# A change to a kernel

A Trainium2 kernel in raw Bass for eight cores. Each change is traced through the code before it is run; then its result is given, and at the end why.

## The inputs

From the reference program:

~~~python
D_MODEL = 1024
BATCH = 8
SEQ = 4096
DEPTH = 1
DEC_BATCH = 2
DEC_SEQ = 8192
GRID_W = 64
MIX_WIDTH = D_MODEL
ATTN_WIDTH = MIX_WIDTH // 2
FOURIER_WIDTH = MIX_WIDTH - ATTN_WIDTH
HEAD_DIM = 64
N_Q_HEADS = ATTN_WIDTH // HEAD_DIM
N_KV_HEADS = 2
GQA_GROUP = N_Q_HEADS // N_KV_HEADS
KV_WIDTH = N_KV_HEADS * HEAD_DIM
N_FOURIER_GROUPS = 4
FOURIER_GROUP_DIM = FOURIER_WIDTH // N_FOURIER_GROUPS
ROPE_THETA = 10000.0
Q_BLOCK = 128
EPS = 1e-6
SPLITS = [ATTN_WIDTH,
          ATTN_WIDTH + KV_WIDTH,
          ATTN_WIDTH + 2 * KV_WIDTH,
          2 * ATTN_WIDTH + 2 * KV_WIDTH,
          2 * ATTN_WIDTH + 2 * KV_WIDTH + FOURIER_WIDTH]
IN_WIDTH = 2 * ATTN_WIDTH + 2 * KV_WIDTH + 2 * FOURIER_WIDTH
def setup_inputs(seed: int = 0) -> dict:
    key = jax.random.key(seed)
    ks = jax.random.split(key, 10)
    f32 = jnp.float32
    x_prompt = jax.random.normal(ks[0], (BATCH, SEQ, D_MODEL), f32)
    x_sample = jax.random.normal(ks[1], (DEC_BATCH, DEC_SEQ, D_MODEL), f32)
    ln_w = 1.0 + 0.02 * jax.random.normal(ks[2], (DEPTH, D_MODEL), f32)
    w_in = jax.random.normal(ks[3], (DEPTH, D_MODEL, IN_WIDTH), f32) * D_MODEL ** -0.5
    q_norm = 1.0 + 0.02 * jax.random.normal(ks[4], (DEPTH, HEAD_DIM), f32)
    k_norm = 1.0 + 0.02 * jax.random.normal(ks[5], (DEPTH, HEAD_DIM), f32)
    w_fourier = jax.random.normal(ks[6], (DEPTH, N_FOURIER_GROUPS, FOURIER_GROUP_DIM, FOURIER_GROUP_DIM), f32) * FOURIER_GROUP_DIM ** -0.5
    b_fourier = 0.02 * jax.random.normal(ks[7], (DEPTH, N_FOURIER_GROUPS, FOURIER_GROUP_DIM), f32)
    w_out = jax.random.normal(ks[8], (DEPTH, MIX_WIDTH, D_MODEL), f32) * MIX_WIDTH ** -0.5
    final_norm = 1.0 + 0.02 * jax.random.normal(ks[9], (D_MODEL,), f32)
    return {"x_prompt": x_prompt, "x_sample": x_sample, "ln_w": ln_w, "w_in": w_in,
            "q_norm": q_norm, "k_norm": k_norm, "w_fourier": w_fourier, "b_fourier": b_fourier,
            "w_out": w_out, "final_norm": final_norm}
~~~

## The kernel

This version passes the check below. Parts that the changes do not touch are left out, as marked.

~~~python
import contextlib
import numpy as np
import ml_dtypes
import concourse.bass as bass
import concourse.mybir as mybir
from concourse.bass_utils import run_bass_kernel_spmd
F32 = mybir.dt.float32
BF16 = mybir.dt.bfloat16
AF = mybir.ActivationFunctionType
ALU = mybir.AluOpType
AX = mybir.AxisListType
bf = ml_dtypes.bfloat16
D = 1024
INW = 2304
EPS = 1e-6
N_CORES = 8
def rope_tab(tok):
    tok = np.asarray(tok)
    row = (tok // 64).astype(np.float32)
    col = (tok % 64).astype(np.float32)
    inv = (np.float32(10000.0) ** (-np.arange(0, 32, 2, dtype=np.float32) / np.float32(32))).astype(np.float32)
    ang = np.concatenate([row[..., None] * inv, col[..., None] * inv], axis=-1).astype(np.float32)
    return np.concatenate([np.cos(ang), np.sin(ang)], axis=-1).astype(np.float32)
def pair(J, c):
    return (0, J // 2) if c == 0 else (c, J - c)
def chunk_cols(J, c):
    a, b = pair(J, c)
    n = 128 // J
    if c:
        return [(a + m * J, ri) for m in range(n) for ri in (0, 1)]
    cols = [(0, 0), (64, 0)]
    for k in [m * J for m in range(1, n)] + [b + m * J for m in range(n)]:
        if k < 64:
            cols += [(k, 0), (k, 1)]
    return cols
def stage1_cols(J, chunks):
    p = np.arange(128)
    out = []
    for c in chunks:
        for k1, ri in chunk_cols(J, c):
            a = 2 * np.pi * p * k1 / 128.0
            out.append(-np.sin(a) if ri else np.cos(a))
    return np.stack(out, 1) / np.sqrt(128.0)
def stage2_mat(J, c, tiles):
    S = 128 * J
    j = np.asarray(tiles, np.int64)
    cols = chunk_cols(J, c)
    out = np.zeros((len(cols), J, 2, 2, 128))
    for t, jt in enumerate(pair(J, c)):
        for p in range(128):
            k = J * p + jt
            th = 2 * np.pi * ((j * k) % S) / S
            for ci, (k1, ri) in enumerate(cols):
                if k1 == k % 128:
                    s = 1.0
                elif (128 - k1) % 128 == k % 128:
                    s = -1.0
                else:
                    continue
                if ri == 0:
                    out[ci, :, 0, t, p] = np.cos(th)
                    out[ci, :, 1, t, p] = -np.sin(th)
                else:
                    out[ci, :, 0, t, p] = s * np.sin(th)
                    out[ci, :, 1, t, p] = s * np.cos(th)
    out = out.reshape(2, 128, 512) / np.sqrt(J)
    return out.transpose(1, 0, 2)
def cs_mats():
    c = np.arange(128)
    a = 2 * np.pi * np.outer(c, c) / 128.0
    return (np.cos(a) / np.sqrt(128.0)).astype(np.float32), (np.sin(a) / np.sqrt(128.0)).astype(np.float32)
NP, NS, NT, NOWN = 32, 64, 96, 48
NC_P, NCH = 16, 24
def is_p(T):
    return T < NP
def nkt(C):
    return NP if C < NC_P else NS
SIZES = (2, 2)
S_BASE = (0, SIZES[0])
ACC = sum(SIZES)
BG = list(range(ACC + 1, 8))
UNITS = [(C, hp, kt) for C in range(NCH) for hp in range(4) for kt in range(nkt(C))]
GROUPS = []
_k = 0
while _k < len(UNITS):
    _n = SIZES[len(GROUPS) % 2]
    GROUPS.append(UNITS[_k:_k + _n])
    _k += _n
NG = len(GROUPS)
GROUP_OF = {u: i for i, g in enumerate(GROUPS) for u in g}
COST = {"tr": 450, "kv": 870, "u": 865, "y1": 216, "kt": 110, "q": 865, "qt": 220, "ga": 865, "gf": 870,
        "fx": 432, "fo": 436, "yt": 220, "out": 865}
def pass1(lo, hi):
    first = [("st", lo), ("st", lo + 1), ("h", lo), ("st", lo + 2), ("h", lo + 1), ("tr", lo)]
    its = []
    for T in range(lo, hi):
        it = []
        if T % 2 == 0:
            it.append(("rk", T // 2))
        if T + 3 < hi:
            it.append(("st", T + 3))
        if T + 2 < hi:
            it.append(("h", T + 2))
        if T + 1 < hi:
            it.append(("tr", T + 1))
        it += [("kv", T), ("u", T, 0), ("u", T, 1)]
        K = T // 2
        if T % 2 and T - lo >= 3:
            it.append(("kt", K - 1))
        if T > lo:
            it.append(("y1", T - 1))
        if T % 2:
            it.append(("kq", K))
        elif T > lo:
            it.append(("kn", K - 1))
        its.append(it)
    K = (hi - 1) // 2
    last = [("y1", hi - 1), ("kn", K), ("kt", K)]
    return first, its, last
def pre_chunk(C):
    A = 2 * C
    return [("q", A, 0), ("q", A, 1), ("q", A + 1, 0), ("q", A + 1, 1)]
def window(C):
    B, N = 2 * (C - 1), 2 * (C + 1)
    prev, nxt = C > 0, C + 1 < NCH
    out = []
    def add(cond, *es):
        if cond:
            out.extend(es)
    add(C == 0, ("wc", 16), ("wc", 17), ("wc", 18), ("wc", 19), ("ga", 0, 0), ("ga", 0, 1), ("ga", 1, 0), ("ga", 1, 1))
    add(nxt, ("rq", N), ("rq", N + 1))
    add(True, ("yl", C))
    add(prev, ("yt", B))
    add(True, ("gf", C, 0, 0), ("gf", C, 0, 1))
    add(prev, ("yt", B + 1))
    add(True, ("gf", C, 1, 0), ("gf", C, 1, 1))
    add(nxt, ("hl", C + 1))
    add(True, ("fx", C, 0))
    add(prev, ("out", B, 0, 0), ("out", B, 0, 1))
    add(True, ("fx", C, 1))
    add(prev, ("out", B, 1, 0), ("out", B, 1, 1))
    add(True, ("fo", C, 0))
    add(prev, ("os", B))
    add(nxt, ("q", N, 0), ("q", N, 1))
    add(True, ("fx", C, 2))
    add(prev, ("of", B), ("out", B + 1, 0, 0), ("out", B + 1, 0, 1))
    add(nxt, ("qn", N))
    add(True, ("fx", C, 3))
    add(prev, ("out", B + 1, 1, 0), ("out", B + 1, 1, 1))
    add(True, ("fo", C, 1))
    add(prev, ("os", B + 1))
    add(nxt, ("q", N + 1, 0), ("q", N + 1, 1), ("ga", N, 0), ("ga", N, 1), ("qt", N))
    add(prev, ("of", B + 1))
    add(nxt, ("qn", N + 1), ("ga", N + 1, 0), ("ga", N + 1, 1), ("qt", N + 1))
    if C == 0:
        k = 20
        late = []
        for i, x in enumerate(out):
            late.append(x)
            if i > 12 and k < 28 and x[0] not in ("u", "q", "ga", "gf", "out"):
                late.append(("wc", k))
                k += 1
        out = late
        assert k == 28
    return out
def tail(C):
    B = 2 * C
    return [("yt", B), ("yt", B + 1), ("out", B, 0, 0), ("out", B, 0, 1), ("out", B, 1, 0), ("out", B, 1, 1), ("os", B),
            ("out", B + 1, 0, 0), ("out", B + 1, 0, 1), ("of", B), ("out", B + 1, 1, 0), ("out", B + 1, 1, 1), ("os", B + 1), ("of", B + 1)]
def cost(x):
    return COST.get(x[0], 0)
def merge(main, side):
    def frac(xs):
        tot = float(sum(cost(x) for x in xs)) or 1.0
        c, out = 0.0, []
        for x in xs:
            second = x[0] in ("u", "q", "ga", "gf", "out") and x[-1] == 1
            out.append((out[-1][0] if second else c / tot, x))
            c += cost(x)
        return out
    both = [(f, 0, n, x) for n, (f, x) in enumerate(frac(main))] + [(f, 1, n, x) for n, (f, x) in enumerate(frac(side))]
    both.sort()
    return [x for _, _, _, x in both]
def make_plan():
    plan = []
    first, its, last = pass1(0, NP)
    plan += first[:3] + [("wc", k) for k in range(8)] + first[3:]
    for T, it in enumerate(its):
        plan += it
        if 16 <= T < 24:
            plan.append(("wc", 8 + T - 16))
        if T == 2:
            plan.append(("hl", 0))
        if T == 20:
            plan += [("rq", 0), ("rq", 1)]
        if T == 26:
            plan += [("q", 0, 0), ("q", 0, 1)]
        if T == 27:
            plan += [("q", 1, 0), ("q", 1, 1), ("qn", 0)]
        if T == 28:
            plan += [("qn", 1)]
        if T == 30:
            plan += [("qt", 0), ("qt", 1)]
    plan += last
    side_first, side_its, side_last = pass1(NP, NT)
    side = side_first + [x for it in side_its for x in it] + side_last
    total = float(sum(cost(x) for x in side))
    sides = [[] for _ in range(NC_P)]
    c, w = 0.0, 0
    for x in side:
        if not (x[0] == "u" and x[2] == 1):
            w = min(NC_P - 1, int(c / total * (NC_P - 0.2)))
        sides[w].append(x)
        c += cost(x)
    bg = []
    for C in range(NCH):
        m = merge(window(C), sides[C]) if C < NC_P else window(C)
        lo, hi = GROUP_OF[C, 0, 0], GROUP_OF[C, 3, nkt(C) - 1]
        tot = float(sum(cost(x) for x in m))
        c, span = 0.0, hi - lo - 6
        at = {}
        for x in m:
            at.setdefault(lo + 3 + int(c / tot * span), []).append(x)
            c += cost(x)
        bg.append(at)
    for i in range(NG):
        plan.append(("A", i))
        for at in bg:
            plan += at.get(i, [])
    plan += tail(NCH - 1)
    return plan
def place_loads(plan, slots):
    first, last = {}, {}
    for n, x in enumerate(plan):
        if x[0] == "st":
            first["x", x[1]] = n
        elif x[0] == "h":
            last["x", x[1]] = n
        elif x[0] == "wc":
            first["w", x[1]] = last["w", x[1]] = n
        elif x[0] == "out" and x[2] == 0 and x[3] == 0:
            first["r", x[1]] = n
        elif x[0] == "of":
            last["r", x[1]] = n
    free = [(-1, s) for s in range(slots)]
    holder = [None] * slots
    at, slot, before = {}, {}, {}
# ... lines 248 to 255 left out
    out = [("xl", k) for k in at.get(-1, [])]
    for n, x in enumerate(plan):
        out.append(x)
        out += [("xl", k) for k in at.get(n, [])]
    return out, slot, before
NX = 4
PLAN, XSLOT, XBEFORE = place_loads(make_plan(), NX)
XVAL, STORED = {}, {}
# ... lines 264 to 273 left out
BANK, BEFORE, LAST_USE = {}, {}, {}
_n, _banks = 0, list(range(8))
for _x in PLAN:
    if _x[0] == "A" and len(_banks) == 8:
        PRE_USE = dict(LAST_USE)
# ... lines 279 to 291 left out
GATE = {}
# ... lines 293 to 297 left out
GATE_SEQ = {n: k for k, n in GATE.items()}
SEQ_OF_C = {}
# ... lines 300 to 316 left out
        return "gs", GATE[use] + 1
    if k == "fx":
        return "xT", 4 * use[1] + use[2] + 1
    if k == "fo":
        return "fo", 2 * (2 * use[1] + use[2]) + 2
    if k == "yt":
        return "yTa", use[1] + 1
    return "ra", 2 * use[1] + use[2] + 1
def build():
    nc = bass.Bass("TRN2", target_bir_lowering=False)
    def din(name, shape, dt=F32):
        return nc.dram_tensor(name, list(shape), dt, kind="ExternalInput").ap()
    xp_d, xs_d = din("xp", [NP, 128, D]), din("xs", [NS, 128, D])
    ln_w = din("ln_w", [D])
    w_in = din("w_in", [D, INW])
    q_norm = din("q_norm", [64])
    k_norm = din("k_norm", [64])
    w_f = din("w_f", [4, 128, 128])
    b_f = din("b_f", [4, 128])
    w_out = din("w_out", [D, D])
    fnorm = din("fnorm", [D])
    rk_d = din("rk", [NT // 2, 128, 2, 64])
    fm_d = din("fm", [128, 160], BF16)
    mt_d = din("mt", [NCH, 128, 2, 512], BF16)
    cc_d = din("cc", [128, 128])
    sc_d = din("sc", [128, 128])
    yp_d = nc.dram_tensor("yp", [NP, 128, D], F32, kind="ExternalOutput").ap()
    yo_d = nc.dram_tensor("yo", [16, 128, D], F32, kind="ExternalOutput").ap()
    hts = nc.dram_tensor("hts", [NOWN, 128, D], BF16, kind="Internal").ap()
    ysp = nc.dram_tensor("ysp", [128, NP, 512], BF16, kind="Internal").ap()
    yss = nc.dram_tensor("yss", [32, NS, 512], BF16, kind="Internal").ap()
    st = contextlib.ExitStack()
    ARENA_BYTES = 207 * 1024
    arena = st.enter_context(nc.sbuf_tensor("arena", [128, ARENA_BYTES // 4], F32))
    psum = st.enter_context(nc.psum_tensor("psum", [128, 4096], F32))
    off = [0]
    def get(shape, dt):
        n = int(np.prod(shape))
        size = (n * (4 if dt == F32 else 2) + 31) // 32 * 32
        a = arena[:, off[0] // 4:(off[0] + size) // 4]
        off[0] += size
        assert off[0] <= ARENA_BYTES, off[0]
        if dt != F32:
            a = a.bitcast(dt)
        a = a[:, 0:n]
        if len(shape) == 2:
            a = a.rearrange("p (a b) -> p a b", b=shape[1])
        elif len(shape) == 3:
            a = a.rearrange("p (a b c) -> p a b c", b=shape[1], c=shape[2])
        return a
    names = ("consts_in ident_ones ident nh vones qc_mm qc wc st sq1 ms rs h trm hT kvm kx vx um ue ym ye "
             "ksq kss kms krs kn kr ktm kT qzero qm qx qsq qss qms qrs qn qr qtm qT gam th gs gfm fxm xT fom fo "
             "qk ex pv rc y ytm yTa om ra bn osq oss oms ors yo").split()
    S = {n: st.enter_context(nc.semaphore(n)) for n in names}
    for n, k in (("x_in", NX), ("stored", NX), ("hs", 3), ("hl", 1), ("rk_in", 2), ("rq_in", 2), ("yw", 2), ("yl", 2)):
        for i in range(k):
            S[n, i] = st.enter_context(nc.semaphore("%s%d" % (n, i)))
    ident = get((128,), BF16)
    fm = get((160,), BF16)
    lnw_col = get((8,), F32)
    gq = get((64,), F32)
    gk = get((64,), F32)
    bfc = get((4,), F32)
    fn_bc = get((D,), F32)
    qc = get((4, 2, 128), BF16)
    nhalf = get((8,), F32)
    wkv = get((8, 256), BF16)
    wu = get((8, 512), BF16)
    wqa = get((8, 1024), BF16)
    wgf = get((8, 512), BF16)
    wo = get((8, 1024), BF16)
    kT = {0: get((NP * 128,), BF16), 1: get((NS * 128,), BF16)}
    vx = {0: get((NP, 2, 65), BF16), 1: get((NS, 2, 65), BF16)}
    xb = [get((D,), F32) for _ in range(NX)]
    hb = [get((D,), BF16) for _ in range(2)]
    hT = [get((8, 128), BF16) for _ in range(3)]
    stt_ = [get((16,), F32) for _ in range(4)]
    kxf = [get((256,), F32) for _ in range(2)]
    ksq = get((256,), F32)
    kta, ktb = get((128,), F32), get((128,), F32)
    kb = [get((256,), BF16) for _ in range(2)]
    kst = [get((12,), F32) for _ in range(2)]
    rkt = [get((2, 64), F32) for _ in range(2)]
    ub = [get((512,), BF16) for _ in range(2)]
    yb = [get((512,), BF16) for _ in range(2)]
    hTc = get((2, 8, 128), BF16)
    qxf = [get((512,), F32) for _ in range(2)]
    qsq = get((512,), F32)
    qta, qtb = get((256,), F32), get((256,), F32)
    qb = [get((512,), BF16) for _ in range(2)]
    qst = [get((24,), F32) for _ in range(2)]
    rqt = [get((64,), F32) for _ in range(2)]
    qT = [get((4, 512), BF16) for _ in range(2)]
    sga = [get((2, 512), BF16) for _ in range(2)]
    sgf = get((4, 256), BF16)
    th = get((512,), F32)
    pT = [get((512 * max(SIZES),), BF16) for _ in range(3)]
    yb2 = get((2, 512), BF16)
    yTa = get((4, 256), BF16)
    yTf = [get((4, 256), BF16) for _ in range(2)]
    mtb = [get((2, 512), BF16) for _ in range(2)]
    y1b = [get((2, 512), BF16) for _ in range(2)]
    xT = [get((512,), BF16) for _ in range(4)]
    rcp = get((4,), F32)
    ost = [get((16,), F32) for _ in range(2)]
    cc_t, sc_t = qsq[:, 0:128], qsq[:, 128:256]
    wf_t = qxf[0].rearrange("p (g d) -> p g d", g=4)
    def bank(i, n=1):
        return psum[:, 512 * i:512 * (i + n)]
    def acc(t, ab):
        return bank(ACC)[:, (t * 2 + ab) * 65:(t * 2 + ab + 1) * 65]
    def job(T):
        return 0 if T < NP else 1
    def x_tile(T):
        return xp_d[T] if T < NP else xs_d[T - NP]
    CONSTS = 16 * 11
    def pe(e):
        def free(use):
            b = BEFORE[use]
            if b is not None:
                e.wait_ge(S[freed(b)[0]], freed(b)[1])
            return bank(BANK[use])
        def scores(i):
            g = GROUPS[i]
            if i < 2:
                for b in range(S_BASE[i], S_BASE[i] + SIZES[i]):
                    if PRE_USE.get(b) is not None:
                        e.wait_ge(S[freed(PRE_USE[b])[0]], freed(PRE_USE[b])[1])
            else:
                e.wait_ge(S["ex"], i - 1)
            for n, (C, hp, kt) in enumerate(g):
                jb = 0 if C < NC_P else 1
                if hp == 0 and kt == 0:
                    e.wait_ge(S["qT"], 2 * C + 2)
                    e.wait_ge(S["kT"], (NP if jb == 0 else NT) // 2)
                ins = e.matmul(bank(S_BASE[i % 2] + n), kT[jb][:, kt * 128:(kt + 1) * 128], qT[C % 2][:, hp, :], start=True, stop=True)
            ins.then_inc(S["qk"], 1)
        def values(i):
            g = GROUPS[i]
            e.wait_ge(S["ex"], i + 1)
            for n, (C, hp, kt) in enumerate(g):
                jb = 0 if C < NC_P else 1
                if kt == 0:
                    H = 4 * C + hp
                    if H:
                        e.wait_ge(S["y"], H)
                    if hp == 0:
                        e.wait_ge(S["vx"], NP if jb == 0 else NT)
                    if H == 0 and PRE_USE.get(ACC) is not None:
                        e.wait_ge(S[freed(PRE_USE[ACC])[0]], freed(PRE_USE[ACC])[1])
                for t in range(2):
                    for ab in range(2):
                        o = n * 512 + ab * 256 + t * 128
                        ins = e.matmul(acc(t, ab), pT[i % 3][:, o:o + 128], vx[jb][:, kt, ab, :],
                                       start=(kt == 0 and t == 0 and ab == 0), stop=(kt == nkt(C) - 1), skip_group_check=True)
            ins.then_inc(S["pv"], 1)
        e.wait_ge(S["consts_in"], CONSTS)
        for g in range(4):
            for ri, cst in enumerate((cc_t, sc_t)):
                e.matmul(bank(g * 2 + ri)[:, 0:128], cst, wf_t[:, g, :], start=True, stop=True).then_inc(S["qc_mm"], 1)
        e.wait_ge(S["qc"], 8)
        e.wait_ge(S["ident"], 1)
        scored = 0
        for x in PLAN:
            k = x[0]
            if k == "A":
                i = x[1]
                while scored <= min(i + 2, NG - 1):
                    scores(scored)
                    scored += 1
                values(i)
            elif k == "tr":
                T = x[1]
                e.wait_ge(S["h"], T + 1)
                ps = free(x).bitcast(BF16)
                for kc in range(8):
                    ins = e.transpose(ps[:, kc * 128:(kc + 1) * 128], hb[T % 2][:, kc * 128:(kc + 1) * 128], ident)
                ins.then_inc(S["trm"], 1)
            elif k == "kv":
                T = x[1]
                e.wait_ge(S["hT"], T + 1)
                e.wait_ge(S["wc"], 8)
                ps = free(x)
                for kc in range(8):
                    ins = e.matmul(ps[:, 0:256], hT[T % 3][:, kc, :], wkv[:, kc, :], start=(kc == 0), stop=(kc == 7))
                ins.then_inc(S["kvm"], 1)
            elif k == "u":
                T, part = x[1:]
                ps = free(x[:2]) if part == 0 else bank(BANK[x[:2]])
                for kc in range(4 * part, 4 * part + 4):
                    ins = e.matmul(ps, hT[T % 3][:, kc, :], wu[:, kc, :], start=(kc == 0), stop=(kc == 7))
                if part == 1:
                    ins.then_inc(S["um"], 1)
            elif k == "y1":
                T = x[1]
                e.wait_ge(S["ue"], T + 1)
                ps = free(x)
                if T < NP:
                    e.matmul(ps, fm[:, 0:128], ub[T % 2], start=True, stop=True).then_inc(S["ym"], 1)
                else:
                    e.matmul(ps[0:32, :], fm[:, 128:160], ub[T % 2], start=True, stop=True).then_inc(S["ym"], 1)
            elif k == "kt":
                K = x[1]
                e.wait_ge(S["kr"], 6 * (K + 1))
                ps = free(x).bitcast(BF16)
                for tl in range(2):
                    ins = e.transpose(ps[:, tl * 128:(tl + 1) * 128], kb[K % 2][:, tl * 128:(tl + 1) * 128], ident)
                ins.then_inc(S["ktm"], 1)
            elif k == "q":
                A, part = x[1:]
                C, t = A // 2, A % 2
                ps = free(x[:2]) if part == 0 else bank(BANK[x[:2]])
                if part == 0:
                    e.wait_ge(S["hl", 0], 16 * (C + 1))
                    e.wait_ge(S["wc"], 16)
                for kc in range(4 * part, 4 * part + 4):
                    ins = e.matmul(ps, hTc[:, t, kc, :], wqa[:, kc, 0:512], start=(kc == 0), stop=(kc == 7))
                if part == 1:
                    ins.then_inc(S["qm"], 1)
            elif k == "qt":
                A = x[1]
                e.wait_ge(S["qr"], 6 * (A + 1))
                ps = free(x).bitcast(BF16)
                for hp in range(4):
                    ins = e.transpose(ps[:, hp * 128:(hp + 1) * 128], qb[A % 2][:, hp * 128:(hp + 1) * 128], ident)
                ins.then_inc(S["qtm"], 1)
            elif k == "ga":
                A, part = x[1:]
                ps = free(x[:2]) if part == 0 else bank(BANK[x[:2]])
                if part == 0:
                    e.wait_ge(S["hl", 0], 16 * (A // 2 + 1))
                for kc in range(4 * part, 4 * part + 4):
                    ins = e.matmul(ps, hTc[:, A % 2, kc, :], wqa[:, kc, 512:1024], start=(kc == 0), stop=(kc == 7))
                if part == 1:
                    ins.then_inc(S["gam"], 1)
            elif k == "gf":
                C, f, part = x[1:]
                ps = free(x[:3]) if part == 0 else bank(BANK[x[:3]])
                if part == 0:
                    e.wait_ge(S["hl", 0], 16 * (C + 1))
                    e.wait_ge(S["wc"], 20)
                fc = 2 * f + part
                for kc in range(8):
                    ins = e.matmul(ps[:, part * 256:(part + 1) * 256], wgf[:, kc, fc * 128:(fc + 1) * 128], hTc[:, :, kc, :],
                                   start=(kc == 0), stop=(kc == 7))
                if part == 1:
                    ins.then_inc(S["gfm"], 1)
            elif k == "fx":
                C, g = x[1:]
                if g == 0:
                    e.wait_ge(S["yl", C % 2], 32 * (C // 2 + 1))
                ps = free(x)
                for b in range(2):
                    ins = e.matmul(ps, y1b[C % 2][:, b, g * 128:(g + 1) * 128], mtb[C % 2][:, b, :], start=(b == 0), stop=(b == 1))
                ins.then_inc(S["fxm"], 1)
            elif k == "fo":
                C, f = x[1:]
                e.wait_ge(S["xT"], 4 * C + 2 * f + 2)
                ps = free(x)
                for gg in range(2):
                    g = 2 * f + gg
                    for ri in range(2):
                        ins = e.matmul(ps[:, gg * 256:(gg + 1) * 256], qc[:, g, ri, :], xT[g][:, ri * 256:(ri + 1) * 256],
                                       start=(ri == 0), stop=(ri == 1))
                ins.then_inc(S["fom"], 1)
            elif k == "yt":
                B = x[1]
                e.wait_ge(S["y"], 4 * (B // 2 + 1))
                ps = free(x).bitcast(BF16)
                for c4 in range(4):
                    ins = e.transpose(ps[:, c4 * 128:(c4 + 1) * 128], yb2[:, B % 2, c4 * 128:(c4 + 1) * 128], ident)
                ins.then_inc(S["ytm"], 1)
            elif k == "out":
                B, half, part = x[1:]
                C, t = B // 2, B % 2
                ps = free(x[:3]) if part == 0 else bank(BANK[x[:3]])
                if part == 0:
                    e.wait_ge(S["yTa"], B + 1)
                    e.wait_ge(S["wc"], 28)
                    src = yTa
                else:
                    e.wait_ge(S["fo"], 4 * C + 4)
                    src = yTf[C % 2]
                for c4 in range(4):
                    ins = e.matmul(ps, src[:, c4, t * 128:(t + 1) * 128], wo[:, 4 * part + c4, half * 512:(half + 1) * 512],
                                   start=(part == 0 and c4 == 0), stop=(part == 1 and c4 == 3))
                if part == 1:
                    ins.then_inc(S["om"], 1)
    def act(e):
        for x in PLAN:
            k = x[0]
            if k == "A":
                i = x[1]
                g = GROUPS[i]
                e.wait_ge(S["qk"], i + 1)
                if i >= 3:
                    e.wait_ge(S["pv"], i - 2)
                elif i == 0:
                    e.wait_ge(S["st"], NP)
                e.activation(pT[i % 3][:, 0:512 * len(g)], bank(S_BASE[i % 2], len(g)), AF.Exp, scale=0.125).then_inc(S["ex"], 1)
            elif k == "st" and x[1] < NP:
                T = x[1]
                e.wait_ge(S["x_in", XSLOT["x", T]], XVAL["x", T])
                if T >= 1:
                    e.wait_ge(S["st"], T)
                if T >= 4:
                    e.wait_ge(S["rs"], T - 3)
                e.activation(pT[0][:, 0:1024], xb[XSLOT["x", T]], AF.Square, accum_out=stt_[T % 4][:, 0:1]).then_inc(S["st"], 1)
            elif k == "kv" and x[1] < NP:
                T = x[1]
                K = T // 2
                ps = bank(BANK[x])
                e.wait_ge(S["kvm"], T + 1)
                if K >= 2:
                    e.wait_ge(S["kr"], 6 * (K - 1))
                e.activation(kxf[K % 2][:, (T % 2) * 128:(T % 2 + 1) * 128], ps[:, 0:128], AF.Copy).then_inc(S["kx"], 1)
                e.activation(vx[0][:, T, :, 0:64], ps[:, 128:256].rearrange("p (a d) -> p a d", a=2), AF.Copy).then_inc(S["vx"], 1)
            elif k == "u" and x[2] == 1 and x[1] < NP:
                T = x[1]
                e.wait_ge(S["um"], T + 1)
                if T >= 2:
                    e.wait_ge(S["ym"], T - 1)
                e.activation(ub[T % 2], bank(BANK[x[:2]]), AF.Copy).then_inc(S["ue"], 1)
            elif k == "y1" and x[1] < NP:
                T = x[1]
                e.wait_ge(S["ym"], T + 1)
                if T >= 2:
                    e.wait_ge(S["yw", T % 2], 16 * (T // 2))
                e.activation(yb[T % 2], bank(BANK[x]), AF.Copy).then_inc(S["ye"], 1)
            elif k == "ga" and x[2] == 1:
                A = x[1]
                n = GATE[x[:2]]
                e.wait_ge(S["gam"], A + 1)
                if n >= 1:
                    e.wait_ge(S["gs"], n)
                e.activation(th, bank(BANK[x[:2]]), AF.Tanh, scale=0.5).then_inc(S["th"], 1)
            elif k == "gf" and x[3] == 1:
                C, f = x[1:3]
                n = GATE[x[:3]]
                e.wait_ge(S["gfm"], 2 * C + f + 1)
                if n >= 1:
                    e.wait_ge(S["gs"], n)
                e.activation(th, bank(BANK[x[:3]]), AF.Tanh, scale=0.5).then_inc(S["th"], 1)
    def dve(e):
        e.wait_ge(S["consts_in"], CONSTS)
        for g in range(4):
            for ri in range(2):
                e.wait_ge(S["qc_mm"], g * 2 + ri + 1)
                e.tensor_copy(qc[:, g, ri, :], bank(g * 2 + ri)[:, 0:128]).then_inc(S["qc"], 1)
        def finalize(C, hp):
            H = 4 * C + hp
            e.wait_ge(S["pv"], GROUP_OF[C, hp, nkt(C) - 1] + 1)
            if H:
                e.wait_ge(S["y"], H)
            a4 = bank(ACC)[:, 0:260].rearrange("p (n d) -> p n d", d=65)
            e.reciprocal(rcp, a4[:, :, 64]).then_inc(S["rc"], 1)
            e.wait_ge(S["rc"], H + 1)
            if hp == 0:
                e.wait_ge(S["gs"], GATE["ga", 2 * C + 1] + 1)
                if C:
                    e.wait_ge(S["ytm"], 2 * C)
            for t in range(2):
                for ab in range(2):
                    c0 = ab * 256 + hp * 64
                    ins = e.scalar_tensor_tensor(yb2[:, t, c0:c0 + 64], acc(t, ab)[:, 0:64], rcp[:, t * 2 + ab:t * 2 + ab + 1],
                                                 sga[C % 2][:, t, c0:c0 + 64], ALU.mult, ALU.mult)
            ins.then_inc(S["y"], 1)
        for x in PLAN:
            k = x[0]
            if k == "A":
                for C, hp, kt in GROUPS[x[1]]:
                    if kt == nkt(C) - 1:
                        finalize(C, hp)
            elif k == "wc":
                w = x[1]
                src = xb[XSLOT["w", w]]
                e.wait_ge(S["x_in", XSLOT["w", w]], XVAL["w", w])
                if w < 8:
                    e.tensor_scalar(wkv[:, w, :], src[:, 0:256], lnw_col[:, w:w + 1], None, ALU.mult)
                    e.tensor_scalar(wu[:, w, :], src[:, 256:768], lnw_col[:, w:w + 1], None, ALU.mult).then_inc(S["wc"], 1)
                elif w < 16:
                    kc = w - 8
                    o = wqa[:, kc, 0:512].rearrange("p (hp ab d) -> p hp ab d", hp=4, ab=2)
                    i = src[:, 0:512].rearrange("p (ab hp d) -> p hp ab d", hp=4, ab=2)
                    e.tensor_scalar(o, i, lnw_col[:, kc:kc + 1], None, ALU.mult)
                    e.tensor_scalar(wqa[:, kc, 512:1024], src[:, 512:1024], lnw_col[:, kc:kc + 1], None, ALU.mult).then_inc(S["wc"], 1)
                elif w < 20:
                    kc = 2 * (w - 16)
                    e.tensor_scalar(wgf[:, kc, :], src[:, 0:512], lnw_col[:, kc:kc + 1], None, ALU.mult)
                    e.tensor_scalar(wgf[:, kc + 1, :], src[:, 512:1024], lnw_col[:, kc + 1:kc + 2], None, ALU.mult).then_inc(S["wc"], 1)
                else:
                    e.tensor_scalar(wo[:, w - 20, :], src, 0.5, None, ALU.mult).then_inc(S["wc"], 1)
            elif k == "st" and x[1] >= NP:
                T = x[1]
                n = T - NP
                s, xt = stt_[T % 4], xb[XSLOT["x", T]]
                e.wait_ge(S["x_in", XSLOT["x", T]], XVAL["x", T])
                e.wait_ge(S["rs"], T - 3)
                e.bn_stats(s[:, 4:10], xt[:, 0:512]).then_inc(S["bn"], 1)
                e.bn_stats(s[:, 10:16], xt[:, 512:1024]).then_inc(S["bn"], 1)
                e.wait_ge(S["bn"], 3 * n + 2)
                e.bn_aggr(s[:, 2:4], s[:, 4:16]).then_inc(S["bn"], 1)
                e.wait_ge(S["bn"], 3 * n + 3)
                e.scalar_tensor_tensor(s[:, 0:1], s[:, 2:3], s[:, 2:3], s[:, 3:4], ALU.mult, ALU.add).then_inc(S["st"], 1)
            elif k == "h":
                T = x[1]
                e.wait_ge(S["rs"], T + 1)
                if T >= 2:
                    e.wait_ge(S["trm"], T - 1)
                e.tensor_scalar(hb[T % 2], xb[XSLOT["x", T]], stt_[T % 4][:, 1:2], None, ALU.mult).then_inc(S["h"], 1)
            elif k == "tr":
                T = x[1]
                e.wait_ge(S["trm"], T + 1)
                if T >= 3:
                    e.wait_ge(S["um"], T - 2)
                    if T - 3 < NOWN:
                        e.wait_ge(S["hs", T % 3], 16 * ((T - 3) // 3 + 1))
                e.tensor_copy(hT[T % 3].rearrange("p a b -> p (a b)"), bank(BANK[x]).bitcast(BF16)).then_inc(S["hT"], 1)
            elif k == "kv" and x[1] >= NP:
                T = x[1]
                K = T // 2
                ps = bank(BANK[x])
                e.wait_ge(S["kvm"], T + 1)
                e.wait_ge(S["kr"], 6 * (K - 1))
                e.tensor_copy(kxf[K % 2][:, (T % 2) * 128:(T % 2 + 1) * 128], ps[:, 0:128]).then_inc(S["kx"], 1)
                e.tensor_copy(vx[1][:, T - NP, :, 0:64], ps[:, 128:256].rearrange("p (a d) -> p a d", a=2)).then_inc(S["vx"], 1)
            elif k == "kq":
                K = x[1]
                e.wait_ge(S["kx"], 2 * K + 2)
                if K:
                    e.wait_ge(S["kss"], K)
                if K >= 2:
                    e.wait_ge(S["krs"], K - 1)
                e.tensor_tensor(ksq, kxf[K % 2], kxf[K % 2], ALU.mult).then_inc(S["ksq"], 1)
                e.wait_ge(S["ksq"], K + 1)
                e.tensor_reduce(kst[K % 2][:, 0:4], ksq.rearrange("p (h d) -> p h d", d=64), AX.X, ALU.add).then_inc(S["kss"], 1)
            elif k == "kn":
                K = x[1]
                e.wait_ge(S["krs"], K + 1)
                for n in range(4):
                    hd = kxf[K % 2][:, n * 64:(n + 1) * 64]
                    ins = e.scalar_tensor_tensor(hd, hd, kst[K % 2][:, 8 + n:9 + n], gk, ALU.mult, ALU.mult)
                ins.then_inc(S["kn"], 1)
            elif k == "kt":
                K = x[1]
                jb = job(2 * K)
                c0 = (2 * K - (0 if jb == 0 else NP)) * 128
                e.wait_ge(S["ktm"], K + 1)
                e.tensor_copy(kT[jb][:, c0:c0 + 256], bank(BANK[x]).bitcast(BF16)[:, 0:256]).then_inc(S["kT"], 1)
            elif k == "u" and x[2] == 1 and x[1] >= NP:
                T = x[1]
                e.wait_ge(S["um"], T + 1)
                e.wait_ge(S["ym"], T - 1)
                e.tensor_copy(ub[T % 2], bank(BANK[x[:2]])).then_inc(S["ue"], 1)
            elif k == "y1" and x[1] >= NP:
                T = x[1]
                e.wait_ge(S["ym"], T + 1)
                e.wait_ge(S["yw", T % 2], 16 * (T // 2))
                e.tensor_copy(yb[T % 2][0:32, :], bank(BANK[x])[0:32, :]).then_inc(S["ye"], 1)
            elif k == "q" and x[2] == 1:
                A = x[1]
                e.wait_ge(S["qm"], A + 1)
                if A >= 2:
                    e.wait_ge(S["qr"], 6 * (A - 1))
                e.tensor_copy(qxf[A % 2], bank(BANK[x[:2]])).then_inc(S["qx"], 1)
                e.wait_ge(S["qx"], A + 1)
                if A:
                    e.wait_ge(S["qss"], A)
                e.tensor_tensor(qsq, qxf[A % 2], qxf[A % 2], ALU.mult).then_inc(S["qsq"], 1)
                e.wait_ge(S["qsq"], A + 1)
                if A >= 2:
                    e.wait_ge(S["qrs"], A - 1)
                e.tensor_reduce(qst[A % 2][:, 0:8], qsq.rearrange("p (h d) -> p h d", d=64), AX.X, ALU.add).then_inc(S["qss"], 1)
            elif k == "qn":
                A = x[1]
                e.wait_ge(S["qrs"], A + 1)
                for n in range(8):
                    hd = qxf[A % 2][:, n * 64:(n + 1) * 64]
                    ins = e.scalar_tensor_tensor(hd, hd, qst[A % 2][:, 16 + n:17 + n], gq, ALU.mult, ALU.mult)
                ins.then_inc(S["qn"], 1)
            elif k == "qt":
                A = x[1]
                C, t = A // 2, A % 2
                e.wait_ge(S["qtm"], A + 1)
                if A == 0:
                    e.wait_ge(S["qzero"], 2)
                if C >= 2 and t == 0:
                    e.wait_ge(S["qk"], GROUP_OF[C - 2, 3, nkt(C - 2) - 1] + 1)
                ps = bank(BANK[x]).bitcast(BF16)[:, 0:512].rearrange("p (h k) -> p h k", h=4)
                e.tensor_copy(qT[C % 2][0:64, :, t * 128:(t + 1) * 128], ps[0:64])
                e.tensor_copy(qT[C % 2][64:128, :, 256 + t * 128:256 + (t + 1) * 128], ps[64:128]).then_inc(S["qT"], 1)
            elif k == "ga" and x[2] == 1:
                A = x[1]
                C, t = A // 2, A % 2
                e.wait_ge(S["th"], GATE[x[:2]] + 1)
                if C >= 2 and t == 0:
                    e.wait_ge(S["y"], 4 * (C - 1))
                e.scalar_tensor_tensor(sga[C % 2][:, t, :], th, 1.0, bank(BANK[x[:2]]), ALU.add, ALU.mult).then_inc(S["gs"], 1)
            elif k == "gf" and x[3] == 1:
                C, f = x[1:3]
                e.wait_ge(S["th"], GATE[x[:3]] + 1)
                if C:
                    e.wait_ge(S["fo"], 2 * (2 * (C - 1) + f) + 2)
                e.scalar_tensor_tensor(sgf[:, 2 * f:2 * f + 2, :].rearrange("p a b -> p (a b)"), th, 1.0, bank(BANK[x[:3]]),
                                       ALU.add, ALU.mult).then_inc(S["gs"], 1)
            elif k == "fx":
                C, g = x[1:]
# ... lines 824 to 837 left out
            elif k == "yt":
                B = x[1]
# ... lines 840 to 851 left out
            elif k == "os":
                B = x[1]
# ... lines 854 to 863 left out
            elif k == "of":
                B = x[1]
# ... lines 866 to 887 left out
    def pool(e):
# ... lines 889 to 898 left out
        for x in PLAN:
            k = x[0]
            if k == "st":
                T = x[1]
# ... lines 903 to 909 left out
            elif k == "kq":
                K = x[1]
# ... lines 912 to 916 left out
            elif k == "kn":
                K = x[1]
# ... lines 919 to 924 left out
            elif k == "q" and x[2] == 1:
                A = x[1]
# ... lines 927 to 931 left out
            elif k == "qn":
                A = x[1]
# ... lines 934 to 939 left out
            elif k == "os":
                B = x[1]
# ... lines 942 to 946 left out
    def sp(e):
# ... lines 948 to 958 left out
        for x in PLAN:
# ... lines 960 to 992 left out
            elif k == "tr" and x[1] < NOWN:
                T = x[1]
                e.wait_ge(S["hT"], T + 1)
                e.dma_start(out=hts[T], in_=hT[T % 3].rearrange("p a b -> p (a b)")).then_inc(S["hs", T % 3], 16)
            elif k == "hl":
                C = x[1]
# ... lines 999 to 1005 left out
            elif k == "rk":
                K = x[1]
# ... lines 1008 to 1010 left out
            elif k == "rq":
                A = x[1]
# ... lines 1013 to 1015 left out
            elif k == "y1":
                T = x[1]
# ... lines 1018 to 1022 left out
            elif k == "yl":
                C = x[1]
# ... lines 1025 to 1033 left out
            elif k == "of":
                B = x[1]
# ... lines 1036 to 1050 left out
_NC = None
_CONST = None
def own_chunks(qr):
    return list(range(8 * qr, 8 * qr + 8))
def tile_order(J, chunks):
    own = [j for c in chunks for j in pair(J, c)]
    return own + [j for j in range(J) if j not in own]
def _consts():
# ... lines 1059 to 1063 left out
    def pairs(tiles, J):
        t = np.stack([rope_tab(J * p + j) for j in tiles])
        return t.reshape(len(tiles) // 2, 2, 128, 64).transpose(0, 2, 1, 3)
# ... lines 1067 to 1079 left out
    _CONST = c
    return c
def kernel(x_prompt, x_sample, ln_w, w_in, q_norm, k_norm, w_fourier, b_fourier, w_out, final_norm):
    global _NC
    if _NC is None:
        _NC = build()
# ... lines 1086 to 1118 left out
~~~

## The check

Each version is built for the chip and then run in the instruction-level simulator with its race detector on. The run must end, and the outputs must be finite and agree with the reference within bounds. A version can fail by a data race, a semaphore race, a deadlock, NaN or inf, wrong values, a read of memory that it has not written, or a refusal by the build. The simulator fills memory that was never written with NaN and refuses most reads of bytes that still belong to an earlier tile. The race detector takes semaphore waits and drains, with what follows from them, as order. Queue order serves between TensorE's matmuls and transposes, except in the row-tile case below; on another engine it does not order a compute instruction's write after an earlier compute instruction's read, whatever the distance. It also counts as data races, when nothing orders them, two engines on one PSUM bank and 32-partition quadrant, reads included; two matmuls from different row tiles of one tiling mode into one bank and quadrant; and two Pool instructions in which different Q7 cores both read or both write the same 16 partitions, the cores being counted from each operand's start partition. A wait on an engine's compute instruction covers its earlier compute instructions. Most reads of SBUF or PSUM bytes last written under another tensor's name are refused, padding included.

## Change 1, to the kernel above

~~~diff
--- before.py
+++ after.py
@@ -75,7 +75,7 @@
     return T < NP
 def nkt(C):
     return NP if C < NC_P else NS
-SIZES = (2, 2)
+SIZES = (3, 2)
 S_BASE = (0, SIZES[0])
 ACC = sum(SIZES)
 BG = list(range(ACC + 1, 8))
@@ -88,6 +88,7 @@
     _k += _n
 NG = len(GROUPS)
 GROUP_OF = {u: i for i, g in enumerate(GROUPS) for u in g}
+UNIT_NO = {u: n for n, u in enumerate(UNITS)}
 COST = {"tr": 450, "kv": 870, "u": 865, "y1": 216, "kt": 110, "q": 865, "qt": 220, "ga": 865, "gf": 870,
         "fx": 432, "fo": 436, "yt": 220, "out": 865}
 def pass1(lo, hi):
@@ -469,7 +470,7 @@
                         o = n * 512 + ab * 256 + t * 128
                         ins = e.matmul(acc(t, ab), pT[i % 3][:, o:o + 128], vx[jb][:, kt, ab, :],
                                        start=(kt == 0 and t == 0 and ab == 0), stop=(kt == nkt(C) - 1), skip_group_check=True)
-            ins.then_inc(S["pv"], 1)
+                ins.then_inc(S["pv"], 1)
         e.wait_ge(S["consts_in"], CONSTS)
         for g in range(4):
             for ri, cst in enumerate((cc_t, sc_t)):
@@ -610,7 +611,7 @@
                 g = GROUPS[i]
                 e.wait_ge(S["qk"], i + 1)
                 if i >= 3:
-                    e.wait_ge(S["pv"], i - 2)
+                    e.wait_ge(S["pv"], UNIT_NO[GROUPS[i - 3][-1]] + 1)
                 elif i == 0:
                     e.wait_ge(S["st"], NP)
                 e.activation(pT[i % 3][:, 0:512 * len(g)], bank(S_BASE[i % 2], len(g)), AF.Exp, scale=0.125).then_inc(S["ex"], 1)
@@ -665,7 +666,7 @@
                 e.tensor_copy(qc[:, g, ri, :], bank(g * 2 + ri)[:, 0:128]).then_inc(S["qc"], 1)
         def finalize(C, hp):
             H = 4 * C + hp
-            e.wait_ge(S["pv"], GROUP_OF[C, hp, nkt(C) - 1] + 1)
+            e.wait_ge(S["pv"], UNIT_NO[C, hp, nkt(C) - 1] + 1)
             if H:
                 e.wait_ge(S["y"], H)
             a4 = bank(ACC)[:, 0:260].rearrange("p (n d) -> p n d", d=65)
~~~

### Trace

1. The hunks, in order.
 - `SIZES = (3, 2)`: `S_BASE` becomes (0, 3), `ACC` 5 and `BG` [6, 7]. Each `pT` buffer grows from 1024 to 1536 elements, and `GROUPS` is recut.
 - `UNIT_NO` numbers the units.
 - `values`: the `pv` increment moves inside the unit loop.
 - `act`: the `pv` wait counts units of group i-3.
 - `finalize`: the `pv` wait counts units.

2. PSUM map. Even groups use banks 0-2, odd groups 3-4, the accumulator bank 5 and background 6-7, so the eight are disjoint. The accumulator takes 260 fp32 of its bank's 512. Each score matmul writes 512 columns into one bank, and the Exp reads `bank(0, 3)`, columns 0:1536. Its output `pT[i % 3][:, 0:1536]` exactly fills the buffer.

3. SBUF, since `pT` grows by 3 × 1024 = 3072 bytes. Running byte totals through `get`: `wo` ends at 60576, both `kT` at 85152, both `vx` at 110112, `xb` at 126496, `hT` at 136736, `rkt` at 143264, `hTc` at 151456, `qb` at 161696, `rqt` at 162400, `th` at 178784, `pT` at 188000, `y1b` at 204384, `ost` at 208640. The limit is 211968, leaving 3328 bytes.

4. Groups. Units number 16·4·32 + 8·4·64 = 4096 = 819·5 + 1, so `NG` is 1639 and the last, even group holds one unit. `len(g)` bounds the Exp and both loops there. Group 0 holds units 0-2, group 1 units 3-4. Units 30-32 form group 12, which straddles heads 0 and 1.

5. Can the straddle deadlock? In `values(12)`, unit 32 has kt 0 and waits `y` >= 1. `finalize(0, 0)` waits `pv` >= 32, and units 0..31 have each incremented `pv` before that PE wait. DVE reaches it at ("A", 12), and its earlier items need PE work earlier in the plan. Its `gs` need is `ga` 1, placed around groups 7-9 of window 0. With an increment only per group this would hang; the moved `ins.then_inc(S["pv"], 1)` prevents it. A later head 0 needs `ytm` >= 2C: the second `yt` lands about lo+7, before the head ends near lo+12.

6. Can PE overwrite the accumulator while DVE reads it? The wait `y` >= H precedes the first matmul of each head, in mid-group too. `finalize` starts only after its last unit's `pv`; the next head cannot begin until `ins.then_inc(S["y"], 1)`.

7. `pT` reuse. Exp 3 waits `UNIT_NO[GROUPS[0][-1]] + 1` = 3, all of group 0. Exp 15 rewrites group 12's buffer and waits 33, so unit 32 has been read. Exp 1638 waits for all units of group 1635. The Trainium skill's TensorE page says matmuls complete in program order, so a count covers earlier units. One engine increments `pv`, so no value can arise two ways. Exp 0 still waits `st` >= 32 for the Square scratch.

8. Score banks: `scores(i)` waits `ex` >= i-1, thus Exp i-2, the last reader of the same base. Groups 0 and 1 wait on `PRE_USE` for banks 0-2 and 3-4, and the first accumulator use on bank 5's.

9. Does `qT` arrive before a chunk that starts mid-group? Units 126-127 with 128 lie at offsets 1-3 modulo 5, so group 50 = {125, 126, 127} and group 51 starts chunk 1. Other chunks do straddle, making the next lo equal to hi. Window items end at lo+3+span = hi-3 at latest, while `scores(hi)` is issued at A hi-2; `qt` therefore precedes it on PE and DVE. Overwriting `qT[C % 2]` waits `qk` for the whole group holding chunk C-2's last unit.

10. Two background banks instead of three: could a use wait on an evacuation queued behind it? Allocation (lines 279 to 291), part of `freed` and the `out` evacuation are left out. The printed rotation inputs keep evacuation in plan order: `u`, `kv`, `q`, `ga`, `gf` are drained at their own entry or second part. Part pairs share a merge fraction, so stay adjacent. For `out`, `freed` names `ra` per half, suggesting a drain per half rather than at `os`; the unseen lines cannot be settled further. Fewer banks then only means an earlier wait.

11. Window order. Only the placement against A entries alters; the order inside each window is unchanged. Windows do not overlap, as one ends by hi-3 and the next begins at lo+3 >= hi+3.

12. Weighing. No ordering fault was found. The riskiest access is DVE's read of bank 5 in a straddling group, closed by the unit-counted `pv` wait and the PE's `y` wait. The remaining doubt is the unseen bank rotation over two banks. The forecast is that the version passes.

Verdict before the run: it passes the check (chance of passing: 88 in 100).

### Result

The version passed the check. It also gave the right result on a Trainium2 chip.

## Why change 1 passed

A near version deadlocked:

~~~text
DeadlockException: Deadlock detected!
simulate(): machine quiescent with 5 timeline(s) still parked — deadlock:
  Core 0: PE waits for DVE, DVE waits for PE.
  Core 0: PE is stuck at I-1464 (EventSemaphore, just before kernel.py:470): y (Sem153) is 0 and must be >= 1. DVE I-37830 (TensorScalarPtr, kernel.py:681) would add 1, but comes 7 instructions after I-37823, where DVE is stuck; 95 more instructions would add to it.
  Core 0: DVE is stuck at I-37823 (EventSemaphore, just before kernel.py:672): pv (Sem151) is 12 and must be >= 13. PE I-1468 (Matmult, kernel.py:470) would add 1, but comes 4 instructions after I-1464, where PE is stuck; 1626 more instructions would add to it.
[cut]
~~~

From that version to this one:

~~~diff
--- before.py
+++ after.py
@@ -89,4 +89,5 @@
 NG = len(GROUPS)
 GROUP_OF = {u: i for i, g in enumerate(GROUPS) for u in g}
+UNIT_NO = {u: n for n, u in enumerate(UNITS)}
 COST = {"tr": 450, "kv": 870, "u": 865, "y1": 216, "kt": 110, "q": 865, "qt": 220, "ga": 865, "gf": 870,
         "fx": 432, "fo": 436, "yt": 220, "out": 865}
@@ -470,5 +471,5 @@
                         ins = e.matmul(acc(t, ab), pT[i % 3][:, o:o + 128], vx[jb][:, kt, ab, :],
                                        start=(kt == 0 and t == 0 and ab == 0), stop=(kt == nkt(C) - 1), skip_group_check=True)
-            ins.then_inc(S["pv"], 1)
+                ins.then_inc(S["pv"], 1)
         e.wait_ge(S["consts_in"], CONSTS)
         for g in range(4):
@@ -611,5 +612,5 @@
                 e.wait_ge(S["qk"], i + 1)
                 if i >= 3:
-                    e.wait_ge(S["pv"], i - 2)
+                    e.wait_ge(S["pv"], UNIT_NO[GROUPS[i - 3][-1]] + 1)
                 elif i == 0:
                     e.wait_ge(S["st"], NP)
@@ -666,5 +667,5 @@
         def finalize(C, hp):
             H = 4 * C + hp
-            e.wait_ge(S["pv"], GROUP_OF[C, hp, nkt(C) - 1] + 1)
+            e.wait_ge(S["pv"], UNIT_NO[C, hp, nkt(C) - 1] + 1)
             if H:
                 e.wait_ge(S["y"], H)
~~~

The place most likely to break is a group that holds the end of one head and the start of the next. With `SIZES = (3, 2)` the period is five units and a head has 32 or 64, so group 12 is units 30, 31 and 32: the last two of head 0 and the first of head 1.

On unit 32 the PE waits `y` >= 1 before it overwrites the accumulator bank. Only `finalize(0, 0)` gives that count, and it waits on `pv`. The line `ins.then_inc(S["pv"], 1)`, now inside the unit loop, lets units 0 to 31 post 32 increments before the PE wait. `finalize` asks for `UNIT_NO[C, hp, nkt(C) - 1] + 1`, which is 32.

In the near version the increment came once per group, after unit 32. The message shows it: `pv` is 12 and must be 13, `GROUP_OF` 12 plus one. PE I-1468, the fourth matmul after the stuck I-1464, would post it, while `y` is 0.

The Exp wait changed unit with the counter: Exp 15 waits for 33, all of group 12. The kernel before the change used `SIZES = (2, 2)`; two divides 32 and 64, so no group straddled heads. The deciding rule, that an increment queued behind a wait on the same engine cannot help to satisfy that wait, comes from the code and the message.

The trace in hindsight. Steps 4 and 5 decided it: they found group 12 and named the hang that a per-group increment would cause, which the near version then showed. Its "the second `yt` lands about lo+7, before the head ends near lo+12" holds for prompt chunks only; in chunk 16 the figures are about lo+12 and lo+25, and the conclusion stands. The other numbers recount correctly, among them 208640 bytes, 1639 groups and the waits of 3 and 33. Step 9's "Other chunks do straddle" holds for some chunks only: chunk 5, for one, begins at unit 640, the first unit of group 256.

Step 10 rested on the left-out bank allocation, part of `freed` and the `out` evacuation. Its "so stay adjacent" is true of the merged list but not of the plan: the slot `lo + 3 + int(c / tot * span)` follows the running cost, so an `A` entry falls between the two parts. No other background item does, and an `A` entry uses other banks, so nothing turned on it. The pass settles that doubt for this plan in the simulator, and the chip run also gave the right result.

To carry over. When group sizes stop dividing the units of a head, find the first group that spans two heads. Check that the count its mid-group wait depends on is posted before that wait, and that every wait on the counter uses the new unit.
